# A change to a kernel

A Trainium2 kernel in raw Bass. Each change is traced through the code before it is run; then its result is given, and at the end why.

## The inputs

From the reference program:

~~~python
D_MODEL = 1024
BATCH = 1
SEQ = 512
DEPTH = 1
ATTN_HEADS = 8
HEAD_DIM = 64
ATTN_WIDTH = ATTN_HEADS * HEAD_DIM
CONV_GROUPS = 8
CONV_CH = D_MODEL - ATTN_WIDTH
MIX_WIDTH = ATTN_WIDTH + CONV_CH
IN_COLS = 3 * ATTN_WIDTH + 2 * CONV_CH
CONV_KERNEL = 31
MOBA_BLOCK = 256
MOBA_TOPK = 3
Q_CHUNK = 128
NUM_BUCKETS = 32
MAX_DISTANCE = 128
D_FF = -(-8 * D_MODEL // (3 * 256)) * 256
RMS_EPS = 1e-6
LN_EPS = 1e-5
NEG_INF = -1e30
ATTN_SCALE = HEAD_DIM ** -0.5
DEPTH_2 = 2
ROT_DIM = HEAD_DIM // 4
ROPE_THETA = 500000.0
Q_BLOCK = 128
EPS = 1e-6
FOX_HEADS = D_MODEL // (2 * HEAD_DIM)
FOX_WIDTH = FOX_HEADS * HEAD_DIM
FOX_FGATE_BIAS = 3.0
DIFF_V_DIM = 2 * HEAD_DIM
DIFF_HEADS = D_MODEL // (2 * DIFF_V_DIM)
DIFF_WIDTH = DIFF_HEADS * DIFF_V_DIM
DSA_HEADS = D_MODEL // (2 * HEAD_DIM)
DSA_NOPE = HEAD_DIM - ROT_DIM
DSA_WIDTH = DSA_HEADS * HEAD_DIM
DSA_KV_RANK = 128
IDX_HEADS = 4
IDX_DIM = 64
IDX_TOPK_MAX = 256
SB_HEADS = D_MODEL // (2 * HEAD_DIM)
D_FF_2 = 2816
def setup_inputs(seed=0):
    out = dict(first_inputs(seed))
    for name, value in second_inputs(seed + 1).items():
        if name != "x":
            out[name + "_2"] = value
    return out
def setup_inputs(seed=0):
    import zlib
    import numpy as np
    out = dict(_drawn_inputs(seed))
    spreads = {}
    factors = {'mix_norm_g': 3.44,
     'conv_ln_g': 2.782,
     'ffn_norm_g': 3.068,
     'ffn_norm_2': 2.965,
     'final_norm_2': 8.077,
     'ev_fgate_b_2': 26.624,
     'ev_subln_2': 4.281,
     'od_kv_norm_2': 8.0,
     'ffn_conv_b_2': 2.908}
    for name, (base, spread) in spreads.items():
        noise = np.random.default_rng([zlib.crc32(name.encode()), seed]).standard_normal(out[name].shape)
        drawn = base * np.exp(spread * noise) if base else spread * noise
        out[name] = __import__('jax').numpy.asarray(drawn.astype(out[name].dtype))
    for name, factor in factors.items():
        out[name] = (out[name] * factor).astype(out[name].dtype)
    return out
~~~

## The kernel

This version passes the check below. Parts that the changes do not touch are left out, as marked.

~~~python
from contextlib import ExitStack
import math
import numpy as np
import concourse.bass as bass
from concourse import mybir
F32 = mybir.dt.float32
F32R = mybir.dt.float32r
BF16 = mybir.dt.bfloat16
I32 = mybir.dt.int32
ALU = mybir.AluOpType
ACT = mybir.ActivationFunctionType
AX = mybir.AxisListType
P = 128
S = 512
D = 1024
DC = D // P
HD = 64
# ... lines 18 to 21 left out
TAPS = 31
PADL = TAPS - 1
# ... lines 24 to 27 left out
SCALE = HD ** -0.5
# ... lines 29 to 35 left out
PHASES = [("in1", 10), ("out1", 4), ("up1", FC), ("down1", 12),
          ("in2", 13), ("out2", 4), ("up2", FC), ("down2", 12),
          ("in3", 11), ("out3", 4), ("up3", FC), ("down3", 12)]
BASE, PAIR = {}, {}
_n = _o = 0
for _name, _k in PHASES:
    BASE[_name], PAIR[_name] = _n, _o
# ... lines 43 to 48 left out
for _name, _k in [("gain", 8 * DC), ("conv_w", 4 * TAPS), ("conv_b", 4), ("ln_g", 4), ("ln_b", 4),
# ... lines 50 to 55 left out
FILLS = [("norm0", 8, 8), ("att1", 8, 4), ("norm1", 8, 8), ("norm3", 8, 8), ("att2", 8, 4),
# ... lines 57 to 68 left out
UPDATE = {"out1": 0, "down1": 1, "norm2": 2, "out2": 3, "down2": 4, "out3": 5, "down3": 6, "norm7": 7}
QKV = {"in1": 0, "in2": 6, "in3": 19}
def bank_free():
    free = {}
    for name, k in PHASES:
        for j in range(4 if name.startswith("down") else k):
            o = PAIR[name] + j
            if name in ("out1", "out2", "out3", "down1", "down2", "down3"):
                free[o] = ("x", DC * UPDATE[name] + 2 * j + 2)
            elif name == "in1":
                free[o] = ("glu", j + 1) if j < 4 else ("qkv", j - 3)
            elif name in ("in2", "in3"):
                free[o] = ("qkv", QKV[name] + j + 1)
# ... lines 82 to 87 left out
def plan_units():
    units, n, m, k = {1: [], 2: [], 3: []}, 0, 0, 0
    for group, (t, kind, p) in enumerate((t, kind, p) for t, kind in KINDS for p in range(4)):
        m = 0 if p == 0 else m
        for qt in range(QT):
            u = Unit()
            u.t, u.kind, u.p, u.qt, u.w = t, kind, p, qt, P * (qt + 1)
            u.n, u.m, u.group, u.first, u.last = n, m, group, qt == 0, qt == QT - 1
            n, m, k = n + 1, m + 1, k + (kind != "sb")
# ... lines 97 to 99 left out
KINDS = ((1, "moba"), (2, "diff"), (2, "fox"), (3, "sb"), (3, "dsa"))
UNITS = plan_units()
AHEAD = 3
def filler_steps():
    plan, step = {}, 0
    for i in range(-AHEAD, 24):
        count = 2 if i < 21 or i == 23 else 3
        plan[i] = [(6 + (step + k) // 8, (step + k) % 8) for k in range(count)]
        step += count
# ... lines 109 to 115 stand in the diff
    return [UNITS[t][i:i + 16] for i in range(0, len(UNITS[t]), 16)]
SEMS = (
    "consts", "add0", "pos_in", "bias_in", "rows_out", "bias_out", "fg_out", "nc_in",
    "whi", "wlo", "slab",
# ... lines 120 to 123 left out
    "pad", "glu_g", "glu", "taps", "ln_sum", "ln_act", "ln_dve", "brow_mm", "brow_ev", "masks",
    "rope_dve", "rope_act",
    "qkv", "rot", "rope_t", "rope_c", "rope", "fg_ev", "fg_act", "fg_dve", "cq_mm", "cq_ev", "age", "dec",
# ... lines 127 to 132 left out
def build(nc, weights, vectors, x_in, positions, bias_rows, buckets, uk, uv,
          squares, ramp, out):
    ctx = ExitStack()
    decay_dram = nc.dram_tensor("decay_rows_scratch", (HEADS, S), F32, kind="Internal").ap()
    rows_dram = nc.dram_tensor("bias_rows_scratch", (HEADS, 640), F32, kind="Internal").ap()
    with ctx:
# ... lines 139 to 166 left out
        ring1, pT1, qk1, v1, bias_t, cu, cacc, brow, bb, oh = area(
            *[(n + "1", s, d) for n, s, d in common],
            ("qk1", [P, 8, S], F32), ("v1", [P, QT, 512], F32), ("bias_t", [P, HEADS, S], F32),
# ... lines 170 to 184 left out
        QK = {1: qk1, 2: qk2, 3: qk3}
        V = {1: v1, 2: v2, 3: v3}
        ps = ctx.enter_context(nc.psum_tensor("ps", [P, 8, 512], F32))
        BX, BT, BO = 3, 4, 6
        KEYS = (1, 2, 3, 0)
        LOGIT_BANK, LOGIT_TILE = (7, 4, 5, 6), (0, 1, 2, 4)
        def lane_rows(lane):
            return slice(HD * lane, HD * lane + HD)
# ... lines 193 to 205 stand in the diff
        landed = [ctx.enter_context(nc.semaphore(f"s_landed{j}")) for j in range(2)]
        s_x = [ctx.enter_context(nc.semaphore(f"s_x_in{c}")) for c in range(DC)]
        s_out = ctx.enter_context(nc.semaphore("s_out"))
# ... lines 209 to 228 left out
        def _(pool):
            def wait(name, value):
                pool.wait_ge(sem[name], value)
# ... lines 232 to 250 left out
            for c in range(1, 6):
                for squares_in, first, total, name in (("sq", 0, 3, "acc2"), ("sq3", 2, 5, "acc3")):
# ... lines 253 to 255 left out
                    step = 2 if name == "acc3" else 1
                    nc.gpsimd.tensor_tensor(tmp[:, total, :], tmp[:, first if c == 1 else total, :],
                                            tmp[:, first + step * (c % 2), :], ALU.add).then_inc(sem[name], 1)
# ... lines 259 to 266 left out
            for u in runs_of(2)[1]:
# ... lines 268 to 280 left out
            wait("slab", BASE["in3"])
# ... lines 282 to 285 left out
        def _(pe):
            def wait(name, value):
                pe.wait_ge(sem[name], value)
# ... lines 289 to 292 left out
            def feature_major(slot, bank, hi, lo, k0, nk, start, stop, fill=None, halves=(0, 1), at=0):
                for k in range(nk):
                    if fill is not None:
                        fill(k0 + k)
                    for half in halves:
                        c = (at + k) * 256 + half * P
                        wh, wl = w_hi[:, slot, c:c + P], w_lo[:, slot, c:c + P]
                        dst = ps[:, bank + half, :]
                        pe.matmul(dst, wh, hi[:, k0 + k, :], start=start and k == 0, stop=False)
                        pe.matmul(dst, wh, lo[:, k0 + k, :], start=False, stop=False)
                        last = pe.matmul(dst, wl, hi[:, k0 + k, :], start=False,
                                         stop=stop and k == nk - 1)
                return last
            def token_major(slot, bank):
                for t in range(QT):
                    dst = ps[:, bank + t // 2, (t % 2) * 256:(t % 2) * 256 + 256]
                    for k in range(DC):
# ... lines 310 to 313 left out
                        last = pe.matmul(dst, al, w_hi[:, slot, c:c + 256], start=False, stop=k == DC - 1)
                return last
            def in_fill(name):
                return lambda k: wait("alo", LOWS[name] + k + 1)
            def project(name, j, fill=None, halves=(0, 1), tokens=False):
                n, o = BASE[name] + j, PAIR[name] + j
                slab_waits(n, o)
                bank = 2 * (o % 2)
                if tokens:
                    last = token_major(n % 2, bank)
                else:
                    last = feature_major(n % 2, bank, a_hi, a_lo, 0, DC, True, True, fill, halves)
                last.then_inc(sem["slab"], 1)
# ... lines 327 to 329 left out
            def last_out(name):
                n, o = BASE[name] + 3, PAIR[name] + 3
                slab_waits(n, o)
                for k in range(DC):
                    last = feature_major(n % 2, 2 * (o % 2), a_hi, a_lo, k, 1, k == 0, k == DC - 1, at=k)
                    last.then_inc(sem["afree" if k < DC - 1 else "slab"], 1)
# ... lines 336 to 339 left out
            def out_half(name, j, k0, fill=lambda k: None):
                n, o = BASE[name] + j, PAIR[name] + j
                if k0 == 0:
                    slab_waits(n, o)
                for k in range(k0, k0 + 4):
                    fill(k)
                    for half in range(2):
# ... lines 347 to 351 left out
                        last = pe.matmul(dst, wl, a_hi[:, k, :], start=False, stop=k == DC - 1)
                if k0:
                    last.then_inc(sem["slab"], 1)
            def out_proj(name, fill):
                wait("oev", UNITS[int(fill[-1])][-1].group + 1)
                wait("alo", LOWS[fill] + (4 if fill != "att3" else 0))
                for j in range(3):
                    project(name, j)
                last_out(name)
            def ffn_up(name, norm, k):
                project(name, 0, in_fill(norm))
                late_sum(k)
                project(name, 1)
                free, value = BANK_FREE[PAIR[name]]
                with pe.Fori(0, FC // 2 - 1) as i:
                    for j in range(2):
                        n = BASE[name] + 2 + j
# ... lines 369 to 371 left out
                        feature_major(n % 2, 2 * (o % 2), a_hi, a_lo, 0, DC, True, True
                                      ).then_inc(sem["slab"], 1)
# ... lines 374 to 377 left out
            def ffn_down(name, f, k):
                for p in range(4):
                    k0 = 0
                    for t, nk in enumerate(DOWN_K):
                        n = BASE[name] + 3 * p + t
# ... lines 383 to 387 left out
                        feature_major(n % 2, 2 * (o % 2), h_hi, h_lo, k0, nk, t == 0, t == 2,
                                      fill).then_inc(sem["slab"], 1)
# ... lines 390 to 396 left out
            def rotate(t, r, chunk):
                if r >= 2:
                    wait("rope_t", r - 1)
                pe.matmul(ps[:, BT + r % 2, :], rotm, QK[t][:, chunk, :], start=True,
# ... lines 401 to 407 stand in the diff
                if u.kind == "diff" and u.first:
# ... lines 409 to 414 stand in the diff
                    f = lane_rows(lane)
                    if u.kind == "dsa":
                        qq, kk = qk3[f, 4 + u.p, q], qk3[f, KEYS[u.p], 0:u.w]
                    else:
                        c = 8 if u.kind in ("diff", "sb") else 0
                        qq, kk = QK[u.t][f, c + u.p, q], QK[u.t][f, c + 4 + u.p, 0:u.w]
                    m = pe.matmul(lane_scores(u, lane), qq, kk, start=True, stop=u.kind != "sb")
                    if u.kind != "sb":
                        m.then_inc(sem["sc"], 1)
                if u.kind == "sb":
# ... lines 425 to 427 left out
            def turn(u):
                for lane in lanes_of(u):
                    diff = u.kind == "diff"
                    wait("pr", 2 * u.n + (2 if diff else lane + 1))
                    if u.n >= 1:
                        wait("pt", 2 * (u.n - 1) + (2 if diff else lane + 1))
                    if u.kind == "fox" and u.m == 3 and lane:
# ... lines 435 to 438 left out
                    m.then_inc(sem["tr"], 2 if diff else 1)
            def values(u):
# ... lines 441 to 446 stand in the diff
                if u.kind == "diff" and u.m == 0:
                    wait("rtok", 1)
                    wait("cq_ev", 1)
                q = slice(u.qt * P, (u.qt + 1) * P)
                for b in range(u.qt + 1):
                    for lane in lanes_of(u):
                        h = 2 * u.p + lane
                        p = PT[u.t][:, (2 * u.n + lane) % 4, b * P:(b + 1) * P]
                        if u.kind == "diff":
                            vv, dst = v2[:, b, 512 + u.p * P:512 + (u.p + 1) * P], ps[:, BO + u.group % 2, q]
                        else:
                            vv = (v4 if u.kind == "dsa" else V[u.t])[:, b, h * HD:(h + 1) * HD]
# ... lines 459 to 470 left out
            def expand_keys(p):
                if p < 2:
                    wait("v_ev", p + 3)
                else:
# ... lines 475 to 486 stand in the diff
                    for k in range(step % 2 * 4, step % 2 * 4 + 4):
                        c = k * 256
                        ah, al = a_hi[:, k, t * P:(t + 1) * P], a_lo[:, k, t * P:(t + 1) * P]
                        pe.matmul(dst, ah, w_hi[:, n % 2, c:c + 256], start=k == 0, stop=False)
                        pe.matmul(dst, ah, w_lo[:, n % 2, c:c + 256], start=False, stop=False)
                        last = pe.matmul(dst, al, w_hi[:, n % 2, c:c + 256], start=False, stop=k == DC - 1)
                if step == 7:
                    last.then_inc(sem["slab"], 1)
            def attend(run, steps={}):
                n, kind = len(run), run[0].kind
                for i in range(-AHEAD, n + 4):
# ... lines 498 to 504 stand in the diff
                        values(run[i - 1])
                    if 0 <= i - 3 < n and run[i - 3].last and run[i - 3].kind == "diff":
                        h = run[i - 3].p
                        wait("df_sq", h + 1)
                        if i < n and run[i].kind != "diff":
                            wait("pt", 2 * run[i].n + 2)
                        if h:
                            wait("df_ln", h)
                        pe.matmul(ps[:, BT + 1, :], ones, tmp[:, 0, :], start=True, stop=True
                                  ).then_inc(sem["df_sum"], 1)
# ... lines 515 to 529 stand in the diff
                          ).then_inc(sem["ln_sum"], 1)
            wait("oev", UNITS[1][-1].group + 1)
            out_half("out1", 0, 0)
# ... lines 533 to 536 left out
            out_half("out1", 1, 0)
            for j in range(2):
                out_half("out1", j, 4, lambda k: wait("alo", LOWS["att1"] + k - 3))
            project("out1", 2)
            last_out("out1")
# ... lines 542 to 546 left out
            project("in2", 0, in_fill("norm3"), halves=(0,))
# ... lines 548 to 551 left out
            for bank, tiles in ((BT, (3, 0, 1)), (BT + 1, (5, 2, 4))):
                for k, part in enumerate(tiles):
                    pe.matmul(ps[:, bank, :], ones, tmp[:, part, :], start=k == 0, stop=k == 2
                              ).then_inc(sem["sums"], 1)
            for j in range(1, 6):
                project("in2", j, tokens=j >= 5)
# ... lines 558 to 566 left out
                if j >= 2:
                    for r in (2 * (j - 2), 2 * (j - 2) + 1):
                        wait("qkv", QKV["in2"] + j)
                        rotate(2, r, 8 + r)
            attend(UNITS[2], STEPS)
            out_proj("out2", "att2")
# ... lines 573 to 578 left out
            def index_logits(b):
                for h in range(IDXH):
# ... lines 581 to 583 left out
                    elif h == IDXH - 1:
# ... lines 585 to 588 left out
            project("in3", 0, in_fill("norm5"))
            late_sum(5)
            project("in3", 1)
            wait("rstd", ROOT[5])
            token_rows(tmp[:, 5, :])
            wait("qkv", QKV["in3"] + 1)
# ... lines 595 to 599 left out
            project("in3", 2, halves=(0,))
            wait("qkv", QKV["in3"] + 2)
            rotate(3, 10, 2)
            rotate(3, 11, 3)
            project("in3", 3)
# ... lines 605 to 608 left out
            project("in3", 4)
            index_logits(2)
            project("in3", 5)
            index_logits(1)
            project("in3", 6)
# ... lines 614 to 618 left out
            project("in3", 7)
# ... lines 620 to 623 left out
            project("in3", 8)
            expand_keys(0)
            expand_keys(1)
            project("in3", 9, tokens=True)
# ... lines 628 to 630 left out
            wait("qkv", QKV["in3"] + 11)
# ... lines 632 to 638 left out
        def _(act):
            A = nc.scalar
            def wait(name, value):
                act.wait_ge(sem[name], value)
            def split(n):
                if n >= NSLAB:
                    return
                act.wait_ge(landed[n % 2], 16 * (n // 2 + 1))
                if n >= 2:
                    wait("slab", n - 1)
                A.copy(w_hi[:, n % 2, :], raw[:, n % 2, :]).then_inc(sem["whi"], 1)
# ... lines 650 to 661 left out
            def root(k):
# ... lines 663 to 666 left out
                A.activation(tmp[:, 5, :], tmp[:, 4, :], ACT.Exp, scale=-0.5).then_inc(sem["rstd"], 1)
            def parts(name):
                for c in range(DC):
                    wait("u", c + 1)
                    A.copy(a_hi[:, c, :], tmp[:, 2 + c % 2, :]).then_inc(sem["ahi"], 1)
# ... lines 672 to 680 left out
            def high(name, k, c):
                if k in AFREE and c < DC - 1:
                    wait("afree", 7 * AFREE[k] + c + 1)
                elif k in AFREE:
                    wait("slab", BASE[name] + 4)
# ... lines 686 to 688 left out
            def late_down(name, k):
# ... lines 690 to 692 left out
                for p in range(4):
                    split(BASE[name] + 3 * p + 2)
                    split(BASE[name] + 3 * p + 3)
# ... lines 696 to 702 left out
                    split(BASE[name] + 3 * p + 4)
            def squares_twice(c):
# ... lines 705 to 708 left out
                A.activation(tmp[:, 2 + 2 * (c % 2), :], xT[:, c, :], ACT.Square, scale=col("gain", DC * 2 + c)
                             ).then_inc(sem["sq3"], 1)
            def roots_twice():
                wait("sums", SUMS[2])
                A.activation(tmp[:, 4, :], ps[:, BT, :], ACT.Ln, bias=col("eps"), scale=1.0 / D
                             ).then_inc(sem["r23_act"], 1)
                wait("r23_act", 1)
                A.activation(tmp[:, 0, :], tmp[:, 4, :], ACT.Exp, scale=-0.5).then_inc(sem["r23_act"], 1)
                A.activation(tmp[:, 1, :], tmp[:, 4, :], ACT.Exp, scale=-1.0).then_inc(sem["r23_act"], 1)
                wait("r23_dve", 1)
                A.activation(tmp[:, 4, :], tmp[:, 2, :], ACT.Ln, bias=col("eps"), scale=1.0 / D
                             ).then_inc(sem["r23_act"], 1)
                wait("r23_act", 4)
                A.activation(tmp[:, 1, :], tmp[:, 4, :], ACT.Exp, scale=-0.5).then_inc(sem["r23_act"], 1)
            def late_phase(name, k):
                act.preload_act_table_set("natural_log_exp_and_others")
                for p in range(3):
                    squares_of(k, 2 * p)
                    squares_of(k, 2 * p + 1)
                    split(BASE[name] + p + 2)
# ... lines 729 to 732 left out
                split(BASE[name] + 5)
                root(k)
            def ffn_first():
                with act.Fori(0, FC // 2) as i:
                    act.preload_act_table_set("silu_and_others")
                    for j in range(2):
                        n = BASE["up1"] + j
                        act.wait_ge(sem["slab"], i * 2 + (n + 1))
                        act.wait_ge(landed[n % 2], i * 16 + 16 * ((n + 2) // 2 + 1))
                        A.copy(w_hi[:, n % 2, :], raw[:, n % 2, :]).then_inc(sem["whi"], 1)
# ... lines 743 to 745 left out
                        A.copy(h_hi[:, i * 2 + j, :], tmp[:, 3 + j, :]).then_inc(sem["hhi"], 1)
            def ffn_conv(name, f):
                cols = COL["ffn2" if f == 1 else "ffn3"]
                with act.Fori(0, FC // 2) as i:
                    act.preload_act_table_set("silu_and_others")
                    for j in range(2):
                        n, before = BASE[name] + j, FC * (f - 1) + j
                        act.wait_ge(sem["slab"], i * 2 + (n + 1))
                        act.wait_ge(landed[n % 2], i * 16 + 16 * ((n + 2) // 2 + 1))
                        A.copy(w_hi[:, n % 2, :], raw[:, n % 2, :]).then_inc(sem["whi"], 1)
                        for g in (1, 0):
# ... lines 757 to 764 left out
                            A.activation(tmp[:, 3 + j if g else 2, :], tmp[:, g, :], ACT.Identity,
                                         bias=b, scale=w).then_inc(sem["lin"], 1)
# ... lines 767 to 769 left out
                        A.copy(h_hi[:, i * 2 + j, :], tmp[:, 3 + j, :]).then_inc(sem["hhi"], 1)
            def exps(u):
                for lane in range(2):
# ... lines 773 to 775 left out
                    A.activation(e, e, ACT.Exp, bias=stat[:, slot, 0:1], scale=-1.0,
                                 accum_out=stat[:, slot, 1:2]).then_inc(sem["ex"], 1)
            def sticks(u):
                for lane in range(2):
# ... lines 780 to 782 left out
                    A.activation(tmp[:, (2 * u.m + lane) % 6, 0:u.w], lane_scores(u, lane), ACT.Sigmoid, scale=-1.0
# ... lines 784 to 788 left out
            def move(u):
                if u.n >= 2:
                    wait("pv", u.n - 1)
                for lane in lanes_of(u):
                    diff = u.kind == "diff"
# ... lines 794 to 799 stand in the diff
                n, kind = len(run), run[0].kind
                ends = {i: u for i, u in enumerate(run) if u.last}
                for i in range(-AHEAD, n + 6):
                    a = i + AHEAD
                    if a < n:
                        if run[a].kind == "sb":
                            sticks(run[a])
                        else:
                            if run[a] is runs_of(3)[1][0]:
                                act.preload_act_table_set("natural_log_exp_and_others")
                            exps(run[a])
                    norms = {k: ends[i - k] for k in (2, 4) if i - k in ends and ends[i - k].kind == "diff"}
                    if 4 in norms:
                        u = norms[4]
                        wait("df_sum", u.p + 1)
                        A.activation(tmp[:, 0, :], ps[:, BT + 1, :], ACT.Ln, bias=col("eps"),
# ... lines 816 to 827 stand in the diff
                        u = norms[2]
                        wait("pv", u.n + 1)
                        if u.p:
                            wait("oev", u.group)
                        A.activation(tmp[:, 0, :], ps[:, BO + u.group % 2, :], ACT.Square
                                     ).then_inc(sem["df_sq"], 1)
                    if 4 in norms:
# ... lines 835 to 841 stand in the diff
            for c in range(1, DC, 2):
                act.dma_start(xT[:, c, :], x_in[c]).then_inc(s_x[c], 16)
# ... lines 844 to 847 left out
            split(0)
            root(0)
            parts("norm0")
            split(1)
            wait("rope_dve", 7)
            A.activation(sinT[:, :], cosT[:, :], ACT.Sin).then_inc(sem["rope_act"], 1)
            A.activation(tmp[:, 1, :], cosT[:, :], ACT.Abs).then_inc(sem["rope_act"], 1)
# ... lines 855 to 861 stand in the diff
                    if j == 0:
                        wait("rope_act", 3)
                    else:
                        wait("glu", j)
# ... lines 866 to 881 stand in the diff
            wait("ln_sum", 8)
            A.activation(tmp[:, 4, :], ps[:, BT + 1, :], ACT.Ln, bias=col("ln_eps"), scale=1.0 / 512
                         ).then_inc(sem["ln_act"], 1)
            wait("ln_act", 5)
            A.activation(tmp[:, 5, :], tmp[:, 4, :], ACT.Exp, scale=-0.5).then_inc(sem["ln_act"], 1)
            for c in range(4):
                wait("ln_dve", 5 + c)
                A.activation(tmp[:, c, :], cacc[:, c, :], ACT.Silu, bias=col("ln_b", c),
                             scale=col("ln_g", c)).then_inc(sem["ln_act"], 1)
                wait("ln_act", 7 + c)
                A.copy(a_hi[:, 4 + c, :], tmp[:, c, :]).then_inc(sem["ahi"], 1)
            late_phase("out1", 1)
# ... lines 894 to 898 left out
            for j in range(6):
                split(BASE["in2"] + j + 2)
                if j == 0:
# ... lines 902 to 904 left out
                    A.activation(fg[:, 1, :], fg[:, 1, :], ACT.Exp, scale=-1.0).then_inc(sem["fg_act"], 1)
# ... lines 906 to 908 left out
            attend(UNITS[2], FILLED)
            late_phase("out2", 4)
# ... lines 911 to 913 left out
            for j in range(11):
                split(BASE["in3"] + j + 2)
                if j == 2:
                    wait("qkv", QKV["in3"] + 3)
                    A.activation(tmp[:, 2, :], ckv[:, :], ACT.Square).then_inc(sem["kv_sq"], 1)
                if j == 3:
                    wait("kv_sum", 1)
                    A.activation(tmp[:, 4, :], ps[:, 6, :], ACT.Ln, bias=col("eps"), scale=1.0 / RANK
                                 ).then_inc(sem["kv_root"], 1)
                    wait("kv_root", 1)
                    A.activation(tmp[:, 3, :], tmp[:, 4, :], ACT.Exp, scale=-0.5).then_inc(sem["kv_root"], 1)
                if 3 <= j < 6:
                    b = 6 - j
                    for h in range(IDXH):
# ... lines 928 to 931 left out
                        elif h == IDXH - 1:
# ... lines 933 to 935 left out
                if j in (6, 7):
                    for t in (2 * j - 12, 2 * j - 11):
                        wait("v_mm", t + 1)
                        A.copy(v4[:, t, :], ps[:, 6 + t % 2, :]).then_inc(sem["v_ev"], 1)
            attend(UNITS[3])
# ... lines 941 to 945 left out
        def _(dve):
            Vv = nc.vector
            def wait(name, value):
                dve.wait_ge(sem[name], value)
            def split(n):
                if n >= NSLAB:
                    return
                wait("whi", n + 1)
                Vv.tensor_tensor(w_lo[:, n % 2, :], raw[:, n % 2, :], w_hi[:, n % 2, :].bitcast(F32),
                                 ALU.subtract).then_inc(sem["wlo"], 1)
# ... lines 956 to 959 left out
            def normed(k, name):
                split(0)
# ... lines 962 to 977 left out
            def out_phase(name):
                per = 3 if name.startswith("down") else 1
                for p in range(4):
                    for t in range(per):
                        n = BASE[name] + per * p + t
                        if t == per - 1:
                            wait("slab", n + 1)
                            bank = 2 * ((PAIR[name] + p) % 2)
# ... lines 986 to 996 left out
            def add_x(name, p):
                wait("slab", BASE[name] + p + 1)
# ... lines 999 to 1013 left out
            def late_down(name, norm, k):
                for p in range(4):
                    split(BASE[name] + 3 * p + 2)
                    split(BASE[name] + 3 * p + 3)
                    wait("slab", BASE[name] + 3 * p + 3)
# ... lines 1019 to 1034 left out
            def ffn_first():
                with dve.Fori(0, FC // 2) as i:
                    for j in range(2):
                        n, o = BASE["up1"] + j, PAIR["up1"] + j
                        dve.wait_ge(sem["slab"], i * 2 + (n + 1))
# ... lines 1040 to 1055 left out
            def ffn_conv(name, f):
                cols = COL["ffn2" if f == 1 else "ffn3"]
                with dve.Fori(0, FC // 2) as i:
                    for j in range(2):
                        n, o = BASE[name] + j, PAIR[name] + j
                        before = FC * (f - 1) + j
                        dve.wait_ge(sem["slab"], i * 2 + (n + 1))
# ... lines 1063 to 1068 left out
                        for tap in (1, 0):
                            for g in (1, 0):
# ... lines 1071 to 1077 left out
                                step = Vv.scalar_tensor_tensor(out=to, in0=tmp[:, g, 0:S - lag], scalar=w, in1=to,
                                                               op0=ALU.mult, op1=ALU.add)
                                if tap == 1:
                                    step.then_inc(sem["fstep"], 1)
                        step.then_inc(sem["fconv"], 1)
# ... lines 1083 to 1087 left out
            for lo, hi, n in ((0, 1, 9), (0, 2, 9), (0, 3, 9), (0, 4, 4 * TAPS - 27)):
# ... lines 1089 to 1093 left out
            def taps(count):
                for _ in range(count):
                    k = done_taps[0]
                    if k == 4 * TAPS:
                        return
                    c, j = tap_order[k]
                    src = cu[:, c, j:j + S]
                    if j == 0:
                        wait("glu", c + 1)
                        Vv.tensor_scalar(cacc[:, c, :], src, col("conv_w", c * TAPS), col("conv_b", c),
                                         ALU.mult, ALU.add).then_inc(sem["taps"], 1)
                    else:
                        wait("taps", latest[c])
                        Vv.scalar_tensor_tensor(out=cacc[:, c, :], in0=src, scalar=col("conv_w", c * TAPS + j),
                                                in1=cacc[:, c, :], op0=ALU.mult, op1=ALU.add
                                                ).then_inc(sem["taps"], 1)
                    done_taps[0] += 1
                    latest[c] = k + 1
            def move_features(name, j, dst, scale, halves=2, pair=None):
                n, o = BASE[name] + j, PAIR[name] + j
                wait("slab", n + 1)
                bank = 2 * (o % 2 if pair is None else pair)
                rows = (r23[:, :] if name == "in2" else tmp[:, 5, :]).unsqueeze(1).to_broadcast([P, halves, S])
                Vv.scalar_tensor_tensor(out=dst, in0=ps[:, bank:bank + halves, :], scalar=scale, in1=rows,
                                        op0=ALU.mult, op1=ALU.mult).then_inc(sem["qkv"], 1)
            def move_tokens(name, j, v, c0, pair=None):
                n, o = BASE[name] + j, PAIR[name] + j
                wait("slab", n + 1)
                bank = 2 * (o % 2 if pair is None else pair)
                Vv.tensor_tensor(v[:, :, c0:c0 + 256], ps[:, bank:bank + 2, :].rearrange(
                    "p b (t c) -> p (b t) c", c=256), small[:, 8:12].unsqueeze(2).to_broadcast([P, QT, 256]),
                    ALU.mult).then_inc(sem["qkv"], 1)
# ... lines 1126 to 1134 left out
            def taken(u):
                if u.n >= 4:
                    wait("tr", 2 * (u.n - 4) + 2)
                for lane in range(2):
# ... lines 1139 to 1142 left out
                    if u.kind == "moba":
                        mask = bias_t[:, h, 0:u.w][:, ::-1]
                    elif u.kind == "fox":
                        wait("dec", u.m + 1)
                        mask = tmp[:, 2 + (2 * u.m + lane) % 4, 0:u.w]
                    elif u.kind == "diff":
# ... lines 1149 to 1152 left out
                    Vv.tensor_tensor_reduce(out=dst, in0=src, in1=mask, scale=-1.0, scalar=3e38, op0=ALU.add,
# ... lines 1154 to 1165 left out
            def factors(u):
# ... lines 1167 to 1170 left out
                if u.kind != "diff":
# ... lines 1172 to 1177 left out
                                 ).then_inc(sem["df_e2"], 1)
                wait("df_e2", u.m + 1)
                Vv.scalar_tensor_tensor(out=e, in0=e, scalar=stat[:, a, 2:3], in1=e2, op0=ALU.mult,
# ... lines 1181 to 1187 stand in the diff
                    move_features("in2", j, qk2[:, c:c + 2, :], SCALE if c < 4 else 1.0, pair=1)
                split(BASE["in2"] + j + 2)
            def attend(run, spare=lambda: None, filled={}):
                n, kind = len(run), run[0].kind
                ends = {i: u for i, u in enumerate(run) if u.last}
                name = f"att{run[0].t}"
                for i in range(-AHEAD, n + 6):
                    a = i + AHEAD
                    if a < n and run[a].kind != "sb":
                        if run[a] is runs_of(3)[1][0]:
                            latent_masks()
                        taken(run[a])
                    if 0 <= a - 1 < n:
                        if run[a - 1].kind == "sb":
                            sb_left(run[a - 1])
                        else:
# ... lines 1204 to 1213 stand in the diff
                        Vv.tensor_tensor(a_lo[:, c, :], ps[:, BO + u.group % 2, :],
                                         a_hi[:, c, :].bitcast(F32), ALU.subtract).then_inc(sem["oev"], 1)
                    if i - 5 in ends and ends[i - 5].kind == "diff":
                        u = ends[i - 5]
                        wait("df_root", u.p + 1)
# ... lines 1219 to 1225 stand in the diff
            for c in range(1, DC):
                wait("sq", c + 1)
# ... lines 1228 to 1248 left out
            normed(0, "norm0")
            split(1)
# ... lines 1251 to 1255 left out
            for part, value in enumerate(TWO_PI):
                rope_step(Vv.scalar_tensor_tensor(out=ang, in0=turns, scalar=-value, in1=ang,
                                                  op0=ALU.mult, op1=ALU.add))
                wait("rope_dve", 4 + part)
# ... lines 1260 to 1266 stand in the diff
                    Vv.tensor_tensor(cu[:, j, PADL:PADL + S], ps[:, 2 * (o % 2), :], tmp[:, 0, :], ALU.mult
                                     ).then_inc(sem["glu"], 1)
                    taps(0 if j == 0 else 2)
                else:
                    taps(3)
                split(BASE["in1"] + j + 2)
                if j == 0:
                    wait("brow_mm", 1)
                    Vv.tensor_copy(brow[:, 0:512], ps[0:HEADS, 6, :]).then_inc(sem["brow_ev"], 1)
                    Vv.tensor_copy(brow[:, 512:640], ps[0:HEADS, 7, 0:P]).then_inc(sem["brow_ev"], 1)
# ... lines 1277 to 1283 stand in the diff
                Vv.scalar_tensor_tensor(out=cacc[:, c, :], in0=ps[:, BT, :], scalar=-1.0 / 512,
                                        in1=cacc[:, c, :], op0=ALU.mult, op1=ALU.add).then_inc(sem["ln_dve"], 1)
# ... lines 1286 to 1291 left out
            late_phase("out1", "norm1", 1)
# ... lines 1293 to 1306 left out
            for j in range(6):
                n, o = BASE["in2"] + j, PAIR["in2"] + j
                if j == 0:
                    wait("slab", n + 1)
                    wait("r23_dve", 2)
                    Vv.tensor_tensor(fg[:, 0, :], ps[0:HEADS, 2 * (o % 2), :], r23[0:HEADS, :], ALU.mult
                                     ).then_inc(sem["qkv"], 1)
                    wait("qkv", QKV["in2"] + 1)
# ... lines 1315 to 1318 left out
                elif j < 5:
                    move_features("in2", j, qk2[:, 2 * j + 6:2 * j + 8, :], SCALE if j < 3 else 1.0)
                else:
                    move_tokens("in2", j, v2, 512 + 256 * (j - 5))
                split(n + 2)
# ... lines 1324 to 1345 left out
            attend(UNITS[2], filled=FILLED)
            late_phase("out2", "norm4", 4)
# ... lines 1348 to 1390 left out
            for j in range(11):
                if j == 0:
                    move_features("in3", 0, qk3[:, 0:2, :], 1.0)
                elif j == 1:
                    move_features("in3", 1, qk3[:, 2:4, :], 1.0)
                elif j == 2:
                    move_features("in3", 2, ckv[:, :].unsqueeze(1), 1.0, halves=1)
                elif j < 9:
                    move_features("in3", j, qk3[:, 2 * (j - 3) + 4:2 * (j - 3) + 6, :],
                                  1.0 if j >= 7 else SCALE)
# ... lines 1401 to 1403 left out
                split(BASE["in3"] + j + 2)
# ... lines 1405 to 1436 left out
            def latent_masks():
                top_rounds(len(rounds))
                wait("taken", 2 * runs_of(3)[0][-1].n + 2)
# ... lines 1440 to 1444 left out
            attend(UNITS[3], lambda: top_rounds(3))
# ... lines 1446 to 1472 left out
def pack_weights(w_in, w_out, w_gate, w_up, w_down, ev_in, ev_out, od_in, od_out, ffn_in, ffn_out):
# ... lines 1474 to 1477 left out
    def down(w):
        for full in slabs(w, every):
            for k0 in (0, 8, 16):
                part = full[:, k0:k0 + 8]
                if part.shape[1] < 8:
# ... lines 1483 to 1489 stand in the diff
    res += slabs(both, halves)
    down(w_down)
# ... lines 1492 to 1505 left out
def pack_vectors(gains, conv_w, conv_b, ln_g, ln_b, ffn_w, ffn_b, subln, kv_norm, fgate_b, lams):
# ... lines 1507 to 1510 left out
    put("conv_w", conv_w.T.reshape(4, P, TAPS).transpose(1, 0, 2).reshape(P, 4 * TAPS))
    for name, a in (("conv_b", conv_b), ("ln_g", ln_g), ("ln_b", ln_b)):
        put(name, a.reshape(4, P).T)
    for layer, name in enumerate(("ffn2", "ffn3")):
# ... lines 1515 to 1527 left out
def kernel(**inputs):
    import concourse.bacc as bacc
    from concourse.bass_utils import run_bass_kernel_spmd
    a = {k: np.asarray(v) for k, v in inputs.items()}
# ... lines 1532 to 1555 left out
    arrays = {k + "_dram": np.ascontiguousarray(v) for k, v in arrays.items()}
    args = [nc.dram_tensor(k, v.shape, mybir.dt.from_np(v.dtype), kind="ExternalInput").ap()
            for k, v in arrays.items()]
    out = nc.dram_tensor("out_dram", (DC, P, S), F32, kind="ExternalOutput").ap()
# ... lines 1560 to 1562 left out
~~~

## The check

Each version is built for the chip and then run in the instruction-level simulator with its race detector on. The run must end, and the outputs must be finite and agree with the reference within bounds. A version can fail by a data race, a semaphore race, a deadlock, NaN or inf, wrong values, a read of memory that it has not written, or a refusal by the build. The simulator fills memory that was never written with NaN and refuses most reads of bytes that still belong to an earlier tile. The race detector takes semaphore waits and drains, with what follows from them, as order. Queue order serves between TensorE's matmuls and transposes, except in the row-tile case below; on another engine it does not order a compute instruction's write after an earlier compute instruction's read, whatever the distance. It also counts as data races, when nothing orders them, two engines on one PSUM bank and 32-partition quadrant, reads included; two matmuls from different row tiles of one tiling mode into one bank and quadrant; and two Pool instructions in which different Q7 cores both read or both write the same 16 partitions, the cores being counted from each operand's start partition. A wait on an engine's compute instruction covers its earlier compute instructions. Most reads of SBUF or PSUM bytes last written under another tensor's name are refused, padding included.

## Change 1, to the kernel above

~~~diff
--- before.py
+++ after.py
@@ -109,7 +109,10 @@
     return plan
 STEPS = filler_steps()
 FILLED = {i: steps[-1][0] for i, steps in STEPS.items() if steps[-1][1] == 7}
-TOKENS = (5, 6, 9, 12)
+TOKENS = {"in1": (6, 9), "in2": (5, 6, 9, 12)}
+STEPS1 = {i: [(7 + k // 8, k % 8) for k in (2 * (i + AHEAD), 2 * (i + AHEAD) + 1)] for i in range(-AHEAD, 9)}
+FILLED1 = {i: steps[-1][0] for i, steps in STEPS1.items() if steps[-1][1] == 7}
+ALONE1 = 8 + AHEAD
 ALONE = 16 + 24 + AHEAD
 LATER = {26: 0, 27: 1, 28: 2, 30: 3}
 def runs_of(t):
@@ -193,13 +196,13 @@
         def lane_ring(u, lane):
             return RING[u.t][:, (2 * u.n + lane) % 8, 0:u.w]
         def lane_scores(u, lane):
-            pair = 0 if u.t == 2 and u.n < ALONE else u.n % 2
+            pair = 0 if shared(u) else u.n % 2
             return ps[:, 2 * pair + lane, 0:u.w]
+        def shared(u):
+            return u.n < {1: ALONE1, 2: ALONE, 3: 0}[u.t]
         def evicted(run, i):
-            late = run[0].t == 2
-            k = 19 if late and i == 24 else -1 if late and i == 21 else i - 2
-            u = run[k] if 0 <= k < len(run) else None
-            return u if u is not None and u.last and u.kind != "diff" else None
+            hold = {1: 9, 2: 24, 3: 0}[run[0].t]
+            return [u for k, u in enumerate(run) if u.last and u.kind != "diff" and max(k + 2, hold) == i]
         def lanes_of(u):
             return (0,) if u.kind == "diff" else (0, 1)
         sem = {name: ctx.enter_context(nc.semaphore("s_" + name)) for name in SEMS}
@@ -401,7 +404,7 @@
                           stop=True).then_inc(sem["rot"], 1)
             def scores(u):
                 q = slice(u.qt * P, (u.qt + 1) * P)
-                if u.t == 2 and 1 <= u.n < ALONE:
+                if u.n >= 1 and shared(u):
                     wait("taken", 2 * u.n)
                 elif u.n >= 2:
                     wait("taken", 2 * (u.n - 1))
@@ -409,6 +412,8 @@
                     wait("rope", 5 + u.p)
                 if u.kind == "fox" and u.first and u.p % 2 == 0:
                     wait("qkv", QKV["in2"] + (9 if u.p == 0 else 12))
+                if u.t == 1 and u.n in (0, 8, ALONE1):
+                    wait("qkv", {0: 3, 8: 5, ALONE1: 6}[u.n])
                 if u.t == 2 and u.n == ALONE:
                     wait("qkv", QKV["in2"] + 13)
                 for lane in range(2):
@@ -441,6 +446,8 @@
                 wait("pt", 2 * u.n + 2)
                 if u.first and u.group >= 2:
                     wait("oev", u.group - 1)
+                if u.t == 1 and u.m == 8:
+                    wait("qkv", 6)
                 if u.t == 2 and u.first and u.p % 2 == 0:
                     j = {"diff": (6, 7), "fox": (10, 13)}[u.kind][u.p // 2]
                     wait("qkv", QKV["in2"] + j)
@@ -475,12 +482,12 @@
                     wait("k_ev", p - 1)
                 pe.matmul(ps[:, 6 + p % 2, :], wuk[:, p, :], ckv[:, :], start=True, stop=True
                           ).then_inc(sem["k_mm"], 1)
-            def filler(j, step):
-                n = BASE["in2"] + j
+            def filler(name, j, step):
+                n = BASE[name] + j
                 if step == 0:
                     wait("wlo", n + 1)
-                    wait("qkv", QKV["in2"] + j)
-                if j not in TOKENS:
+                    wait("qkv", QKV[name] + j - (4 if name == "in1" else 0))
+                if j not in TOKENS[name]:
                     last = feature_major(n % 2, 2, a_hi, a_lo, step, 1, step == 0, step == DC - 1, at=step)
                 else:
                     t, dst = step // 2, ps[:, 2 + step // 4, (step // 2 % 2) * 256:(step // 2 % 2) * 256 + 256]
@@ -498,7 +505,7 @@
                     if i + AHEAD < n:
                         scores(run[i + AHEAD])
                     for j, step in steps.get(i, ()):
-                        filler(j, step)
+                        filler(f"in{run[0].t}", j, step)
                     if 0 <= i < n:
                         turn(run[i])
                     if 1 <= i <= n:
@@ -515,15 +522,14 @@
             pe.wait_ge(sem["consts"], 32)
             wait("add0", DC - 1)
             pe.matmul(ps[:, BT, :], ones, tmp[:, 3, :], start=True, stop=True).then_inc(sem["sums"], 1)
-            for j in range(10):
-                project("in1", j, in_fill("norm0") if j == 0 else None, tokens=j >= 8)
+            for j in range(7):
+                project("in1", j, in_fill("norm0") if j == 0 else None, tokens=j >= 6)
                 if j == 0:
                     pe.wait_ge(sem["bias_in"], 32)
                     pe.matmul(ps[0:HEADS, 6, :], bb[:, :], oh[:, 0:512], start=True, stop=True)
                     pe.matmul(ps[0:HEADS, 7, 0:P], bb[:, :], oh[:, 512:640], start=True,
                               stop=True).then_inc(sem["brow_mm"], 1)
-            wait("qkv", 6)
-            attend(runs_of(1)[0])
+            attend(UNITS[1], STEPS1)
             wait("taps", 4 * TAPS)
             for c in range(4):
                 pe.matmul(ps[:, BT, :], ones, cacc[:, c, :], start=c == 0, stop=c == 3
@@ -794,6 +800,17 @@
                     wait("tr", 2 * u.n + (2 if diff else lane + 1))
                     A.copy(PT[u.t][:, (2 * u.n + lane) % 4, 0:u.w], ps[:, BT + lane, 0:u.w]
                            ).then_inc(sem["pt"], 2 if diff else 1)
+            def move_first(j, pair):
+                wait("slab", BASE["in1"] + j + 1)
+                bank = ps[:, 2 * pair:2 * pair + 2, :]
+                if j in TOKENS["in1"]:
+                    c = 0 if j == 6 else 256
+                    A.copy(v1[:, :, c:c + 256], bank.rearrange("p b (t c) -> p (b t) c", c=256)
+                           ).then_inc(sem["qkv"], 1)
+                else:
+                    c = {4: 0, 5: 4, 7: 2, 8: 6}[j]
+                    A.activation(qk1[:, c:c + 2, :], bank, ACT.Copy, scale=SCALE if c < 4 else 1.0
+                                 ).then_inc(sem["qkv"], 1)
             def out_chunk(u):
                 return (4 if u.kind in ("diff", "sb") else 0) + u.p
             def attend(run, filled={}):
@@ -816,12 +833,13 @@
                                      scale=1.0 / P).then_inc(sem["df_ln"], 1)
                     if 0 <= i < n:
                         move(run[i])
+                    if i in filled and run[0].t == 1:
+                        move_first(filled[i], 1)
                     if i in filled:
-                        split(BASE["in2"] + filled[i] + 2)
-                    u = evicted(run, i)
-                    if u is not None:
-                        if u.kind == "fox" and u.p == 0:
-                            wait("slab", BASE["in2"] + 13)
+                        split(BASE[f"in{run[0].t}"] + filled[i] + 2)
+                    for u in evicted(run, i):
+                        if u.p == 0 and u.kind in ("moba", "fox"):
+                            wait("slab", BASE["out1"] if u.t == 1 else BASE["out2"])
                         wait("pv", u.n + 1)
                         A.copy(a_hi[:, out_chunk(u), :], ps[:, BO + u.group % 2, :]).then_inc(sem["ahi"], 1)
                     if 2 in norms:
@@ -835,7 +853,7 @@
                         u = norms[4]
                         wait("df_ln", u.p + 1)
                         A.activation(tmp[:, 0, :], tmp[:, 0, :], ACT.Exp, scale=-0.5).then_inc(sem["df_root"], 1)
-                    if filled and i in LATER:
+                    if run[0].t == 2 and i in LATER:
                         u = ends[4 * LATER[i] + 3]
                         wait("oev", u.group + 1)
                         A.copy(a_hi[:, 4 + u.p, :], qk2[:, 8 + u.p, :]).then_inc(sem["ahi"], 1)
@@ -855,7 +873,7 @@
             wait("rope_act", 2)
             A.activation(cosT[:, :], tmp[:, 1, :], ACT.Sin, bias=col("half_pi"), scale=-1.0
                          ).then_inc(sem["rope_act"], 1)
-            for j in range(10):
+            for j in range(7):
                 n, o = BASE["in1"] + j, PAIR["in1"] + j
                 if j < 4:
                     wait("slab", n + 1)
@@ -866,16 +884,9 @@
                     A.activation(tmp[:, 0, :], ps[:, 2 * (o % 2) + 1, :], ACT.Sigmoid).then_inc(sem["glu_g"], 1)
                 split(n + 2)
                 if j >= 4:
-                    wait("slab", n + 1)
-                    bank = ps[:, 2 * (o % 2):2 * (o % 2) + 2, :]
-                    if j < 8:
-                        A.activation(qk1[:, 2 * (j - 4):2 * (j - 4) + 2, :], bank, ACT.Copy,
-                                     scale=SCALE if j < 6 else 1.0).then_inc(sem["qkv"], 1)
-                    else:
-                        A.copy(v1[:, :, 256 * (j - 8):256 * (j - 7)], bank.rearrange(
-                            "p b (t c) -> p (b t) c", c=256)).then_inc(sem["qkv"], 1)
+                    move_first(j, o % 2)
             act.preload_act_table_set("natural_log_exp_and_others")
-            attend(runs_of(1)[0])
+            attend(UNITS[1], FILLED1)
             for c in range(4):
                 wait("ln_dve", c + 1)
                 A.activation(tmp[:, c, :], cacc[:, c, :], ACT.Square).then_inc(sem["ln_act"], 1)
@@ -1181,7 +1192,7 @@
                                         op1=ALU.add).then_inc(sem["pr"], 2)
             fills = {"att1": 0, "att2": 0, "att3": 0}
             def filled_slab(j):
-                if j in TOKENS:
+                if j in TOKENS["in2"]:
                     move_tokens("in2", j, v2, {6: 768, 9: 0, 12: 256}[j], pair=1)
                 else:
                     c = {7: 0, 8: 4, 10: 2, 11: 6}[j]
@@ -1204,10 +1215,11 @@
                             factors(run[a - 1])
                     if 0 <= i < n:
                         spare()
-                    if i in filled:
+                    if i in filled and run[0].t == 2:
                         filled_slab(filled[i])
-                    u = evicted(run, i)
-                    if u is not None:
+                    elif i in filled:
+                        split(BASE["in1"] + filled[i] + 2)
+                    for u in evicted(run, i):
                         fills[name] += 1
                         c = (4 if u.kind == "sb" else 0) + u.p
                         wait("ahi", FILL[name] + fills[name])
@@ -1219,7 +1231,7 @@
                         Vv.scalar_tensor_tensor(out=qk2[:, 8 + u.p, :], in0=ps[:, BO + u.group % 2, :],
                                                 scalar=small[:, 6:7], in1=tmp[:, 0, :], op0=ALU.mult,
                                                 op1=ALU.mult).then_inc(sem["oev"], 1)
-                    if filled and i in LATER:
+                    if run[0].t == 2 and i in LATER:
                         u = ends[4 * LATER[i] + 3]
                         fills[name] += 1
                         low(4 + u.p, qk2[:, 8 + u.p, :], FILL[name] + fills[name])
@@ -1260,7 +1272,7 @@
             rope_step(Vv.tensor_scalar(ang, ang, 3.1415925, -3.1415925, ALU.min, ALU.max))
             wait("rope_dve", 7)
             wait("rope_act", 3)
-            for j in range(10):
+            for j in range(7):
                 o = PAIR["in1"] + j
                 if j < 4:
                     wait("glu_g", j + 1)
@@ -1277,7 +1289,7 @@
                 else:
                     taps(7)
             wait("bias_out", 16 * HEADS)
-            attend(runs_of(1)[0], lambda: taps(3))
+            attend(UNITS[1], lambda: taps(4), FILLED1)
             wait("taps", 4 * TAPS)
             wait("ln_sum", 4)
             for c in range(4):
@@ -1483,7 +1495,7 @@
                     part = np.concatenate([part, np.zeros((P, 8 - part.shape[1], 256), np.float32)], axis=1)
                 res.append(part)
     res += slabs(w_in, [np.concatenate([r(1536 + P * j, P), r(2048 + P * j, P)]) for j in range(4)]
-                 + [r(256 * j, 256) for j in range(6)])
+                 + [r(256 * j, 256) for j in (0, 2, 4, 1, 3, 5)])
     res += slabs(w_out, every)
     both = np.concatenate([w_gate, w_up], axis=1)
     halves = [np.concatenate([r(P * j, P), r(FF + P * j, P)]) for j in range(FC)]
~~~

### Trace

1. The diff, hunk by hunk.
 - `TOKENS` becomes a dict. `STEPS1`, `FILLED1` and `ALONE1 = 11` are new.
 - `lane_scores` and `shared`: layer 1 scores use PSUM banks 0-1 while u.n < 11. `evicted` returns a list with hold 9 or 24.
 - PE `scores`, `values`: new `qkv` waits for layer 1. `filler` takes a name, with bank 2 as destination.
 - PE main: seven in1 projections, then `attend(UNITS[1], STEPS1)`; `wait("qkv", 6)` goes.
 - ACT: `move_first(j, pair)`, the fill branch in `attend`, the eviction loop, seven in1 trips.
 - DVE: fill branch, eviction loop, seven trips, `taps(4)`.
 - Host: the in1 q/k/v slab order becomes (0, 2, 4, 1, 3, 5).

2. Slab content. Old slabs 4-9 hold columns q0, q1, k0, k1, v0, v1 (256 each). New: j=4 is r(0) = q0, j=5 is r(512) = k0, j=6 is r(1024) = v0, j=7 is r(256) = q1, j=8 is r(768) = k1, j=9 is r(1280) = v1. `move_first` puts 4→chunk 0, 5→4, 7→2, 8→6, scaled by SCALE for c < 4, and 6→v1 column 0, 9→column 256. `TOKENS["in1"] = (6, 9)` and `tokens=j >= 6` agree, and token tile t goes to bank t//2, half t%2 in both forms. Values agree.

3. Filler schedule. `STEPS1` runs i = -3..8, two steps each: 24 steps, so j = 7 at i = -3..0, 8 at 1..4, 9 at 5..8. `FILLED1 = {0: 7, 4: 8, 8: 9}`. `runs_of(1)[0]` and `UNITS[1]` are both the 16 units of one kind, moba p 0..3, qt 0..3, since `runs_of` slices by 16.

4. Filler bank. Slab n = BASE["in1"] + j with in1 first, so BASE = PAIR = 0. Slabs 0-6 use pair o % 2: j=4 pair 0, j=5 pair 1, j=6 pair 0. Filler 7 uses banks 2-3, last read by ACT's move of j=5. Its step 0 waits `qkv` ≥ 7-4 = 3, covering j=4, 5, 6. Filler 8 waits 4, which is j=7's move; filler 9 waits 5. Banks 2-3 are free each time.

5. Scores banks. Units 0-10 use banks 0-1; unit 0 waits `qkv` ≥ 3, after j=6's move out of pair 0. Units 1-10 wait `taken` ≥ 2·u.n, so the previous unit's scores are read. Unit 11 is odd, uses banks 2-3, and waits `qkv` ≥ 6 (j=9 moved) and `taken` ≥ 20. Unit 12 uses pair 0 with `taken` ≥ 22: units 0-10 taken, correct. Unit 13 waits 24, covering unit 11.
 Issue place: unit 11 is scored at i = 8, before `filler` at i = 8 in `attend` on PE! At i = 8, `scores(run[11])` comes first, then filler (9, 6) and (9, 7). The wait `qkv` ≥ 6 needs j=9's move, which waits `slab` ≥ 10, incremented by step 7 of filler 9.

6. Is the step number right? `ALONE1 = 8 + AHEAD` and the loop is `for i in range(-AHEAD, n + 4)` with `scores(run[i + AHEAD])` preceding `for j, step in steps.get(i, ())`. Steps at i = 8: 2·(8+3) = 22 and 23, giving (7 + 22//8, 6) = (9, 6) and (9, 7). With i + AHEAD = 11 = ALONE1, unit 11 is reached before them. Compare layer 2: ALONE = 16 + 24 + 3 = 43 as u.n. UNITS[2] holds diff (16) and fox (16), 32 units with n = 0..31 if n restarts per layer.7. Correction to step 6: `n` is set once before the loop over KINDS and the printed lines never reset it, so layer 2 has n = 16..47. ALONE = 43 is then index 27, scored at i = 24, one trip after the last layer 2 fillers (`range(-AHEAD, 24)`, last i = 23). Layer 1's last fillers are at i = 8, yet unit 11 is scored at i = 8 itself. The two constants are not alike.

8. Can `qkv` reach 6 otherwise? Before in2, `qkv` is raised by `move_first` alone in the printed lines: j = 4, 5, 6 before `attend`, then 7, 8, 9 through `filled`, six in all. `QKV = {"in1": 0, "in2": 6, ...}` confirms six for in1. So value 6 is j = 9's move, and no earlier event can supply it.

9. Can `slab` reach 10 otherwise? `move_first(9, 1)` waits `slab` ≥ BASE["in1"] + 9 + 1 = 10. The increments are seven from `project` and one each from step 7 of fillers 7, 8 and 9. Step 7 of filler 9 is queued on PE behind `wait("qkv", 6)` of unit 11. PE executes its stream in order, so that increment is never issued. ACT's own path is stuck too: at i = 8 `exps(run[11])` comes before `move_first`, and it needs unit 11's probabilities, which need its scores. A cycle on PE, ACT and DVE follows.

10. Earlier trips reach that point? Unit 0 waits `qkv` 3 at i = -3: supplied by j = 6. Unit 8 waits `qkv` 5 at i = 5: filler 8's last step is at i = 4, and ACT moves it at i = 4. On ACT at i = 4 `exps(run[7])` comes first, and unit 7's scores were issued by PE at i = 4, so ACT can pass. Filler 9's step 0 at i = 5 waits `qkv` 5 likewise. `values` of m = 8 would wait `qkv` 6 at i = 9, which is after the fillers and harmless by itself. So i = 8 is reached.

11. Slab ring. `split(filled + 2)` on ACT after trips 0, 4, 8 prepares slabs 9, 10, 11, and its wait `slab` ≥ n-1 is 8, 9, 10. The main in1 loop prepares up to slab 8 at j = 6 (`split(n + 2)`), where `slab` ≥ 7 is met by project 6. DVE's `split` follows `whi`. These close.

12. Evictions. With hold 9, unit 3 (k + 2 = 5) and unit 7 (k + 2 = 9) both give i = 9, then unit 11 at 13 and unit 15 at 17. `a_hi` is read by fillers through i = 8, and ACT's first eviction waits `slab` ≥ BASE["out1"] = 10, so the overwrite is guarded. Group 2's values wait `oev` ≥ 1 at i = 9, when unit 8 is valued; DVE supplies that at its own i = 9 from unit 3's eviction. DVE at i = 9 first takes unit 12 and computes factors of unit 11, scored before PE's `values` on unit 8, so that order has no new cycle.

13. Taps. Seven trips give 0 + 2 + 2 + 2 for j < 4 by `taps(0 if j == 0 else 2)`, the later trips up to 7 each, and `taps(4)` over 16 attention trips adds 64. Whether 4·31 = 124 is filled depends on the lines between, left out; DVE waits `taps` ≥ 124 afterwards. This is later than the stop of step 9.

14. Weighing. The first fault met is at PE trip i = 8: unit 11 waits for a move of slab 9 whose last two matmul steps stand later in the same PE stream. It depends on no timing, since only that move can bring `qkv` to 6. No race or wrong value found before it on the printed lines. The forecast is a deadlock.

Verdict before the run: it deadlocks (chance of passing: 3 in 100).

### Result

The version deadlocked.

~~~text
DeadlockException: Deadlock detected!
simulate(): machine quiescent with 57 timeline(s) still parked — deadlock:
  core 0 I-1054: parked on SemWait { wait: SyncWait { sync_type: semaphore, id: 150, ant_name: Some("s_qkv"), wait_mode: sem_ge_imm, wait_value: Some(6), wait_reg: None }, receive_overhead_ns: 29 }
  core 0 I-11121: parked on SemWait 
~~~

## Trying a fix

Steps 5 and 9: I-1054 parks on `s_qkv` ≥ 6 at unit 11; the second line is cut. `ALONE1` must exceed 11 and, where later units of the layer still alternate score banks, be odd, since 12 would let unit 12 overwrite unit 11 untaken. Beyond step 13, printed taps total 27 + 30 + 64 = 121, not 124; `taps(5)` supplies them.

~~~diff
--- before.py
+++ after.py
@@ -113,5 +113,5 @@
 STEPS1 = {i: [(7 + k // 8, k % 8) for k in (2 * (i + AHEAD), 2 * (i + AHEAD) + 1)] for i in range(-AHEAD, 9)}
 FILLED1 = {i: steps[-1][0] for i, steps in STEPS1.items() if steps[-1][1] == 7}
-ALONE1 = 8 + AHEAD
+ALONE1 = 10 + AHEAD
 ALONE = 16 + 24 + AHEAD
 LATER = {26: 0, 27: 1, 28: 2, 30: 3}
@@ -1290,5 +1290,5 @@
                     taps(7)
             wait("bias_out", 16 * HEADS)
-            attend(UNITS[1], lambda: taps(4), FILLED1)
+            attend(UNITS[1], lambda: taps(5), FILLED1)
             wait("taps", 4 * TAPS)
             wait("ln_sum", 4)
~~~

Units 11 and 12 stay in pair 0 behind `taken` 22 and 24. Unit 13 is scored at i = 10, after filler 9, and its wait for 24 leaves unit 14's wait for 26 covering unit 12. Seven trips give 57 taps and sixteen calls up to 80, capped at 124. The late double eviction has no printed cycle. Left-out slab loading and scratch aliases remain the risk. Chance of passing: 84 in 100.

The patched version passed the check.

The run confirms both edits together; neither was tested alone, and the patched version was not run on a chip. The patch cures the fault: `ALONE1` = 13 puts the wait behind slab 9's last steps, and `taps(5)` offers 80 taps where 67 remain. It gives up the alternating score banks for units 11 and 12, which stay in banks 0-1. No other printed place needs mending.

## Why change 1 failed

A wait can be met only if the instruction it depends on does not stand behind it in the same engine's stream. This follows from in-order issue and holds on every schedule. Before the change, `wait("qkv", 6)` stood ahead of `attend(runs_of(1)[0])` and behind all ten in1 projections, so the matmuls that ACT's last in1 move waits for were always earlier in the PE stream. In change 1 unit 11's wait stands ahead of the last two steps of filler 9, which that move needs.

The second fault has its own rule: a wait for a total needs increments issued that add up to at least that total. The old loop offered 87 taps and attention 48, against 124. Shortening the loop to seven trips took 30 away, and `taps(4)` gave back 16.

A chip would hang too: each engine has its own instruction stream, and the Trainium skill's page on hangs lists unsatisfiable semaphore waits among the causes.

The trace in hindsight. The forecast was right; steps 5, 8 and 9 decided it.

Step 9, "it needs unit 11's probabilities": `exps` produces them with `ACT.Exp`; its input is what DVE's `taken` leaves, and its wait lines are left out. The cycle stands anyway through `slab` 10.

Step 13, "the later trips up to 7 each": this is false, and so is its claim that the deciding lines are left out. The `else` with `taps(7)` follows directly on the printed `if j == 0:` block, so every trip from j = 1 on adds 7: trips 1 to 3 give 2 + 7 each and trips 4 to 6 give 3 + 7 each. With the cycle cured alone, DVE would still stop at `wait("taps", 4 * TAPS)` with three taps never issued, a second deadlock by the printed code, though not run. The patched version issues them within attention through `taps(5)`.

To carry over. When work is interleaved into a software-pipelined loop, compare the trip that issues a wait with the trip, and the place inside it, that issues the last instruction the wait depends on; if both stand on one engine, the wait must come later in that stream. When a loop that also carries side work is shortened, recount that work against the total waited for.
